# A change to a kernel

A Trainium2 kernel in raw Bass. Each change is traced through the code before it is run; then its result is given, and at the end why.

## The inputs

From the reference program:

~~~python
D_MODEL = 1024
BATCH = 1
SEQ = 256
DEPTH = 2
CTX_LEN = 256
GRID_W = 64
N_MIXERS = 2
N_MOD = 9
D_FF = 2816
S5_GROUP = 16
S5_GROUPS = D_MODEL // S5_GROUP
S5_STATE = 64
GDN_HEADS = 8
GDN_DK = D_MODEL // GDN_HEADS
GDN_DV = D_MODEL // GDN_HEADS
GDN_CONV = 5
GDN_CHUNK = 64
EPS = 1e-6
N_LAYERS_A = (DEPTH + 1) // 2
N_LAYERS_B = DEPTH // 2
kernel_name = "hybrid_s5_gdn_macaron_prefix_dit"
~~~

The reference program's inputs, by name, type and shape:

~~~text
x: float32 [1, 256, 1024]
c: float32 [1, 1024]
ctx: float32 [1, 256, 1024]
c_ctx: float32 [1024]
mod_w: float32 [2, 1024, 9216]
mod_b: float32 [2, 9216]
norm_g: float32 [2, 3, 1024]
ffn_w13: float32 [2, 2, 1024, 5632]
ffn_w2: float32 [2, 2, 2816, 1024]
s5_a_re: float32 [1, 2, 64, 64]
s5_a_im: float32 [1, 2, 64, 64]
s5_log_dt: float32 [1, 2, 64]
s5_b_re: float32 [1, 2, 64, 64, 16]
s5_b_im: float32 [1, 2, 64, 64, 16]
s5_c_re: float32 [1, 2, 64, 16, 64]
s5_c_im: float32 [1, 2, 64, 16, 64]
s5_d: float32 [1, 1024]
s5_glu_w: float32 [1, 1024, 2048]
s5_glu_b: float32 [1, 2048]
gdn_w_in: float32 [1, 1024, 4128]
gdn_conv_w: float32 [1, 5, 3072]
gdn_a_log: float32 [1, 2, 8]
gdn_dt_bias: float32 [1, 2, 8]
gdn_norm_g: float32 [1, 128]
gdn_w_out: float32 [1, 1024, 1024]
final_g: float32 [1024]
~~~

## The kernel

This version passes the check below. Parts that the changes do not touch are left out, as marked.

~~~python
from contextlib import ExitStack
import numpy as np
import concourse.bass as bass
from concourse import mybir
F32 = mybir.dt.float32
F32R = mybir.dt.float32r
ACT = mybir.ActivationFunctionType
ALU = mybir.AluOpType
P = 128
D = 1024
KT = D // P
CTX = 256
LAT = 256
T = CTX + LAT
FF = 2816
FT = FF // P
PARTS = [(0, 8), (8, 16), (16, FT)]
# ... lines 18 to 20 left out
ROWS = LAT // GRID_W
# ... lines 22 to 26 left out
L = 8
# ... lines 28 to 32 left out
H = 8
CH = 128
NCH = T // CH
SUB = CH // 2
def ffn_phases(f):
    return [one for p, (t0, t1) in enumerate(PARTS)
            for one in ((f"f{f}p{p}a", t1 - t0, BLK), (f"f{f}p{p}b", KT // 2, 2 * (t1 - t0) * P))]
PHASES = [*ffn_phases(0), ("glu", KT, BLK), *ffn_phases(1), *ffn_phases(2), ("gdn", 2 * H, BLK), ("wo", KT // 2, BLK),
          *ffn_phases(3)]
BASE = {}
_at = 0
for _n, _b, _c in PHASES:
    BASE[_n] = _at
# ... lines 46 to 59 left out
PE_GROUPS = 4
def mods_where(f, p):
    g = MODS_IN.get((f, p))
    return g is not None and g >= PE_GROUPS
CONSTS = ["mean", "one", "eye", "tri0", "tri1", "strict0", "strict1", "blocks", "joins", "m16"]
# ... lines 65 to 73 stand in the diff
SLOT_KIND = "".join(n[4] * b for n, b, _ in PHASES if n[:2] == "f0")
GATES_BEFORE = [SLOT_KIND[:j].count("a") for j in range(len(SLOT_KIND) + 1)]
TWO_PI = [6.28125, 0.0019350051879882812, 3.01991598196e-07]
PREP_ANGLE = 8
GATE_G = 10
def program(nc, A, out):
    ctx = ExitStack()
    with ctx:
# ... lines 82 to 84 left out
            return [sem(f"{name}{i}") for i in range(2)]
        def sb(name, shape, dt=F32, stack=None):
            return (stack or ctx).enter_context(nc.sbuf_tensor(name, shape, dt))
        x = sb("x", [P, KT, T])
        raw = sb("raw", [P, 2, BLK])
# ... lines 90 to 96 stand in the diff
        ng = sb("ng", [P, 2, 3, KT])
        fg = sb("fg", [P, KT])
        rstd = sb("rstd", [P, T])
        std = sb("std", [P, T])
        epst = sb("epst", [P, 1])
# ... lines 102 to 110 left out
        PS = ctx.enter_context(nc.psum_tensor("PS", [P, 8, 512], F32))
        def const(name):
            return consts[:, CONSTS.index(name), :]
        ffn = ExitStack()
        hidh = sb("hidh", [P, PARTS[0][1], T], F32R, ffn)
        hidl = sb("hidl", [P, PARTS[0][1], T], F32R, ffn)
# ... lines 117 to 121 left out
        gt = sb("gt", [P, 2, T], F32, ffn)
        hh = sb("hh", [P, KT, T], F32R, ffn)
        hl = sb("hl", [P, KT, T], F32R, ffn)
        ffn.close()
        nrm = ExitStack()
        tmp = sb("tmp", [P, KT, T], F32, nrm)
# ... lines 128 to 143 left out
        blk_done = pair("blk_done")
        sum_step = sem("sum_step")
        sq_ready = sem("sq_ready")
        ss_ready = sem("ss_ready")
        std_ready = sem("std_ready")
        rstd_ready = sem("rstd_ready")
        rstd_spread = sem("rstd_spread")
        rstd_kept = sem("rstd_kept")
        nt_ready = sem("nt_ready")
        hh_ready = sem("hh_ready")
        norm_done = sem("norm_done")
        sil_ready = pair("sil_ready")
        gt_ready = pair("gt_ready")
        hidh_ready = pair("hidh_ready")
        hid_ready = pair("hid_ready")
        x_ready = pair("x_ready")
# ... lines 160 to 162 left out
        def mm3(pe, dst, slot, c, xh, xl, first, last):
            w_h, w_l = whi[:, slot, c:c + P], wlo[:, slot, c:c + P]
            pe.matmul(dst, w_h, xh, start=first, stop=False)
            pe.matmul(dst, w_h, xl, start=False, stop=False)
            return pe.matmul(dst, w_l, xh, start=False, stop=last)
        def mm3_pair(pe, dsts, slot, cs, xh, xl, first, last):
            for part_, moving in enumerate((xh, xl, xh)):
                of = wlo if part_ == 2 else whi
# ... lines 171 to 176 stand in the diff
                sp.wait_ge(wlo_ready[half][s], 1 + use)
                sp.dma_start(raw[:, s, c], blk[:, c]).then_inc(raw_in[half][s], 16)
        def load_block(sp, name, j):
            load_halves(sp, name, j % 2, (BASE[name] + j) // 2, A["w_" + name][j])
        def load_blocks(sp, name, first=0, end=None):
            with sp.Fori(first, COUNT[name] // 2 if end is None else end) as i:
# ... lines 183 to 185 left out
        def weights_in(pe, half, s, use):
            pe.wait_ge(wlo_ready[half][s], 1 + use + 1)
        def split_hi(act, s, use):
            act.wait_ge(blk_done[s], 1 + use)
            for half in range(2):
# ... lines 191 to 203 stand in the diff
                split(eng, 1, u0 + i)
# ... lines 205 to 211 stand in the diff
                work(n - 1, 1)
        def halves(c0):
            return [w for w in range(2) if w * CTX >= c0]
        def cols(w):
            return slice(CTX * w, CTX * w + CTX)
        def part(t, k, w, turned):
            v = t[:, bass.ds(k, 1), cols(w)]
            if w and turned:
                return v.rearrange("p a (c r) -> p (a r) c", r=ROWS)
            return v.rearrange("p a (r c) -> p (a r) c", r=ROWS)
        def s5_part(k, w):
            return hS[:, k // 2, :, k % 2, KC * w:KC * w + KC]
        def natural_sk(t, k, w):
            return t[:, bass.ds(k, 1), cols(w)].rearrange("p a (k s) -> p (a s) k", s=L)
        def sums_bank(m):
            return 6 if m else 5
        def norm_act(act, m):
            if m:
                root_act(act, m)
            if m < len(NORMS):
                shift_act(act, m)
# ... lines 233 to 241 stand in the diff
                    act.activation(sq0[:, k, :], x[:, k, :], ACT.Square).then_inc(sq_ready, 1)
            act.wait_ge(ss_ready, m + 1)
            n = (T - c0) // 4
            act.activation(std[:, 0:n], PS[:, sums_bank(m), 0:n], ACT.Sqrt, bias=epst[:, 0:1]).then_inc(std_ready, 1)
        def keep_rstd(act, m):
            c0 = NORMS[m][2]
            act.wait_ge(nt_ready, pieces_before(m) + 2 * len(halves(c0)))
            act.activation(rstd[:, c0:T], PS[:, sums_bank(m), c0:T], ACT.Copy).then_inc(rstd_kept, 1)
        def kept_before(m):
            return sum(k != "s5" for _, _, _, k in NORMS[:m])
        def shift_act(act, m):
            layer, n, c0, feeds = NORMS[m]
            act.wait_ge(mods_ready, mods_done(layer, n, 0))
            b = pieces_before(m)
            if feeds == "s5":
                tables_stored(act)
                for k in range(KT):
                    for w in range(2):
                        act.wait_ge(nt_ready, b + 2 * k + w + 1)
                        shift = mods[:, layer, 3 * n * KT + k:3 * n * KT + k + 1, w:w + 1].rearrange("p a b -> p (a b)")
                        act.activation(s5_part(k, w), natural_sk(tmp, k, w), ACT.Identity, bias=shift).then_inc(hh_ready, 1)
# ... lines 263 to 265 left out
            def high_part(k):
                for j, w in enumerate(halves(c0)):
                    act.wait_ge(nt_ready, b + len(halves(c0)) * k + j + 1)
                    shift = mods[:, layer, bass.ds(3 * n * KT + k, 1), w:w + 1].rearrange("p a b -> p (a b)")
                    act.activation(part(hh, k, w, feeds == "gdn"), part(tmp, k, w, False), ACT.Identity,
                                   bias=shift).then_inc(hh_ready, 1)
            high_part(0)
            keep_rstd(act, m)
            with act.Fori(1, KT) as k:
                high_part(k)
        def norm_pe(pe, m):
            c0 = NORMS[m][2] if m < len(NORMS) else CTX
            if m:
                pe.wait_ge(sum_step, SUM_STEPS * m)
            n = (T - c0) // 4
            def sums(t, first, last_):
                for q in range(4):
                    last = pe.matmul(PS[32 * q:32 * q + 32, sums_bank(m), 0:n], const("mean")[:, 0:32], t[:, c0 + n * q:c0 + n * q + n],
                                     start=first, stop=last_, tile_position=(0, 32 * q))
                return last
            if m == 0:
                for k in range(KT):
                    pe.wait_ge(sq_ready, k + 1)
                    last = sums(sq0[:, k, :], k == 0, k == KT - 1)
# ... lines 290 to 297 stand in the diff
            pe.wait_ge(rstd_ready, m + 1)
# ... lines 299 to 305 stand in the diff
            def updated(q, n):
                pool.wait_ge(x_ready[q], u0 + n)
            def square(dst, dt):
                xv = x[:, bass.ds(dt, 1), c0:T].rearrange("p a t -> p (a t)")
# ... lines 310 to 336 stand in the diff
                        scalar=gs[:, layer, n, bass.ds(k, 1), w:w + 1].rearrange("p a b -> p (a b)"),
                        in1=rstd[:, cols(w)] if kept else PS[:, sums_bank(m), cols(w)],
                        op0=ALU.mult, op1=ALU.mult).then_inc(nt_ready, 1)
            def low_part(k):
                for j, w in enumerate(hs):
                    dve.wait_ge(hh_ready, b + len(hs) * k + j + 1)
                    dve.wait_ge(nt_ready, b + len(hs) * k + j + 1)
                    turned = feeds == "gdn"
                    dve.scalar_tensor_tensor(
# ... lines 346 to 352 stand in the diff
                    if k in (5, 7):
                        place_inputs(dve, (k - 5) // 2)
                return
# ... lines 356 to 361 stand in the diff
                low_part(k)
            low_part(KT - 1)
        def final_dve(dve):
# ... lines 365 to 382 stand in the diff
            return (g, PARTS[p][1] - PARTS[p][0]) if g else (None, 0)
        def ffn_pe(pe, f):
            c0, stage = NORMS[NORM_OF_FFN[f]][2], X_STAGE_OF_FFN[f]
            made = pieces_before(NORM_OF_FFN[f], ("ffn", "gdn"))
            for p, (t0, t1) in enumerate(PARTS):
# ... lines 388 to 411 stand in the diff
                            tables_room_pe(pe, BASE[b] + 2 * i + s)
                        weights_in(pe, 0, s, BASE[b] // 2 + i)
                        for q in range(2):
                            pe.wait_ge(x_ready[q], 1 + X_BEFORE[stage] + KT // 2 * p + 2 * i + s)
                            for k in range(n):
                                if n * q + k == HALF // P:
                                    weights_in(pe, 1, s, BASE[b] // 2 + i)
                                if s == 0 and q == 0 and k >= n - 2:
                                    pe.wait_ge(hid_ready[k % 2], 1 + pairs + n // 2)
                                last = mm3(pe, PS[:, 4 + q, c0:T], s, (n * q + k) * P, hidh[:, k, c0:T], hidl[:, k, c0:T],
# ... lines 422 to 424 left out
                                if g and 2 * i + s == (0 if hosts == KT else 2):
                                    mods_turn(pe, g)
                            else:
                                last.then_inc(blk_done[s], 1)
                        if g and hosts + 2 * i + s < KT:
# ... lines 430 to 436 stand in the diff
        def ffn_act(act, f):
            c0 = NORMS[NORM_OF_FFN[f]][2]
            for p, (t0, t1) in enumerate(PARTS):
                a, b, n = f"f{f}p{p}a", f"f{f}p{p}b", t1 - t0
                g, hosts = (None, 0) if mods_where(f, p) else mods_after(f, p)
                pairs = FT // 2 * f + t0 // 2
# ... lines 443 to 445 left out
                def silu(i, s):
                    act.wait_ge(blk_done[s], 1 + BASE[a] // 2 + i + 1)
                    act.wait_ge(hid_ready[s], 1 + pairs + i)
                    act.activation(gt[:, s, c0:T], PS[:, s, c0:T], ACT.Silu).then_inc(sil_ready[s], 1)
                    if f == 0:
                        tables_act(act, BASE[a] + 2 * i + s)
                def after_split(i, s):
                    if g and hosts < KT and (i, s) == (1, 0):
# ... lines 454 to 460 stand in the diff
        def ffn_dve(dve, f):
            c0 = NORMS[NORM_OF_FFN[f]][2]
            layer, n_ = NORMS[NORM_OF_FFN[f]][0:2]
            for p, (t0, t1) in enumerate(PARTS):
                a, b, n = f"f{f}p{p}a", f"f{f}p{p}b", t1 - t0
                g, hosts = mods_after(f, p)
                pairs = FT // 2 * f + t0 // 2
                def gate(i, s):
# ... lines 469 to 472 left out
                    dve.wait_ge(sil_ready[s], pairs + i + 1)
                    dve.tensor_tensor(gt[:, s, c0:T], gt[:, s, c0:T], PS[:, 2 + s, c0:T], ALU.mult).then_inc(gt_ready[s], 1)
                    if f == 0:
                        tables_dve(dve, BASE[a] + 2 * i + s)
                def update(i, s):
                    if not mods_where(f, p) and g and (i, s) == ((0, 0) if hosts == KT else (1, 0)):
                        mods_take(dve, g)
                    if p == 0 and g and (i, s) == (0, 0):
# ... lines 481 to 498 stand in the diff
                if order == "sk":
                    xv = xv.rearrange("p a (k s) -> p (a s) k", s=L)
                    pv = None
                elif order == "turned":
                    xv = xv.rearrange("p a (r c) -> p (a r) c", r=ROWS)
                    pv = PS[:, bank, 0:LAT].rearrange("p (c r) -> p r c", r=ROWS)
                else:
                    xv = xv.rearrange("p a t -> p (a t)")
                last = dve.scalar_tensor_tensor(
                    out=xv, in0=pv, scalar=hg[:, layer, n, bass.ds(dt, 1), w:w + 1].rearrange("p a b -> p (a b)"),
                    in1=xv, op0=ALU.mult, op1=ALU.add)
            return last
        def ffn_pool(pool, f):
            c0 = NORMS[NORM_OF_FFN[f]][2]
            for p, (t0, t1) in enumerate(PARTS):
                pairs = FT // 2 * f + t0 // 2
                if p:
                    pool.wait_ge(blk_done[1], 1 + BASE[f"f{f}p{p - 1}b"] // 2 + KT // 4)
                def low_parts(i):
                    for s in range(2):
                        pool.wait_ge(gt_ready[s], 1 + pairs + i + 1)
                        pool.tensor_copy(hidh[:, bass.ds(2 * i + s, 1), c0:T], gt[:, s:s + 1, c0:T]).then_inc(hidh_ready[s], 1)
                        pool.wait_ge(hidh_ready[s], pairs + i + 1)
                        pool.tensor_tensor(hidl[:, bass.ds(2 * i + s, 1), c0:T], gt[:, s:s + 1, c0:T],
                                           hidh[:, bass.ds(2 * i + s, 1), c0:T].bitcast(F32), ALU.subtract)\
# ... lines 524 to 526 left out
                loop(pool, (t1 - t0) // 2, f == 0, low_parts)
# ... lines 528 to 536 left out
        def mods_landed(eng, g, k):
            if g == 0 and MS <= k < 6:
                eng.wait_ge(mod0_in[k // 2 - 1], 32)
            else:
                eng.wait_ge(mod_in[k % MS], 16 * ((KT * (g - 1) + k) // MS + 3 if g else 1 + (k >= 6)))
        def mods_step(pe, g, k, bank):
            if k == 0 and g:
                pe.wait_ge(mod_rows, g)
            mods_landed(pe, g, k)
            weights = modw[:, k % MS, :] if g else first_group(k)
            for j in range(4):
                last = pe.matmul(PS[32 * j:32 * j + 32, bank, :], cvec[:, k, :], weights[:, 512 * j:512 * j + 512],
                                 start=k == 0, stop=k == KT - 1, tile_position=(0, 32 * j))
            last.then_inc(mod_used[k % MS], 1)
        def mods_rows(act, g, bank):
            act.wait_ge(mod_used[MS - 1], 1 + KT // MS * (g + 1))
            act.wait_ge(mod_turned, g)
            act.activation(rows[:, :], PS[:, bank, :], ACT.Copy).then_inc(mod_rows, 1)
        def mods_turn(pe, g):
# ... lines 556 to 559 left out
            for t in range(4):
                dst = PS[:, 6, 0:32].rearrange("p (j t w) -> p j t w", j=4, w=2)[:, :, t, :]
# ... lines 562 to 579 left out
        def mods_take(dve, g):
# ... lines 581 to 583 left out
            dve.tensor_tensor(vector, PS[:, 6, 0:32].rearrange("p (a w) -> p a w", w=2),
                              bias.unsqueeze(2).to_broadcast([P, 16, 2]), ALU.add).then_inc(mods_ready, 1)
            dve.wait_ge(mods_ready, (MODS_DONE[g - 1] if g else 1) + 1)
            mods_derived(dve, g)
        def mods_derived(dve, g):
            vector = mods[:, :, :, :].rearrange("p l a w -> p (l a) w")[:, 16 * g:16 * g + 16, :]
            for h_ in range(2):
                layer, n, kind = vector_kind(2 * g + h_)
                one = vector[:, KT * h_:KT * h_ + KT, :]
                if kind == 1:
                    dve.scalar_tensor_tensor(out=gs[:, layer, n, :, :], in0=one, scalar=1.0,
                                             in1=ng[:, layer, n, :].unsqueeze(2).to_broadcast([P, KT, 2]),
                                             op0=ALU.add, op1=ALU.mult).then_inc(mods_ready, 1)
                elif kind == 2:
                    dve.tensor_scalar(hg[:, layer, n, :, :], one, 1.0 if n == 1 else 0.5, None, ALU.mult).then_inc(mods_ready, 1)
# ... lines 599 to 634 left out
        U = sb("U", [P, G, NK], F32, s5st)
# ... lines 636 to 847 left out
        def bx_dve(dve, b, r):
# ... lines 849 to 852 left out
            for d in range(2):
# ... lines 854 to 856 left out
                dst = bx[:, r, d::2, :, :]
# ... lines 858 to 876 left out
        def cx_dve(dve, b, r):
# ... lines 878 to 881 left out
            for d in range(2):
                pr, pi = (powers(b, i, d, 0, L + 1, d == 1) for i in range(2))
                first = channels(cf[:, :, (0, 2)[r], :], d, L + 1)
                ci = channels(cf[:, :, 1, :], d, L + 1)
                dst = cx[:, r, d::2, :, :]
# ... lines 887 to 895 left out
        def banks_free(pe, j, turned, lags):
# ... lines 897 to 900 left out
            if SLOT_KIND[j:j + 2] == "ab":
                pe.wait_ge(gt_ready[0], 1 + GATES_BEFORE[j + 1] // 2)
            if SLOT_KIND[j:j + 2] == "aa":
                for q in range(2):
                    pe.wait_ge(x_ready[q], 1 + SLOT_KIND[:j].count("b"))
        def tables_pe(pe, j):
            for b in range(NB5):
                for r in range(2):
                    if j == TABLE_AT[b] + 2 + 2 * r:
                        banks = after_next_slot(j)
                        pe.wait_ge(bx_ready, 2 * b + r + 1)
                        banks_free(pe, j, 2 * b + r, b + r)
                        for q in range(2):
                            for i in range(4):
                                last = pe.transpose(PS[:, banks[q], i * P:(i + 1) * P],
                                                    bx[:, r, 4 * q + i, :, :].rearrange("p a b -> p (a b)"), const("eye"))
                            last.then_inc(bxT_ready, 1)
                if j == TABLE_AT[b] + 3:
                    banks_free(pe, j, 2 * b + 1, b)
                    z_pe(pe, b, after_next_slot(j)[0])
        def tables_room_pe(pe, j):
            for b in range(NB5):
                for r in range(2):
                    if j == TABLE_AT[b] + 2 + 2 * r + 2:
                        pe.wait_ge(vws_ready, 2 * (2 * b + r + 1))
                if j == TABLE_AT[b] + 5:
                    pe.wait_ge(zs_ready, b + 1)
# ... lines 928 to 964 left out
        def tables_stored(eng):
            eng.wait_ge(et_out, 16)
            eng.wait_ge(vw_out, 16 * 2 * NB5)
            eng.wait_ge(z_out, 16 * L * NB5)
            for r in range(2):
                eng.wait_ge(cx_out[r], 16 * NB5)
# ... lines 971 to 977 left out
        def s5_sp(sp):
            tables_stored(sp)
            for q in range(2):
                sp.wait_ge(x_ready[q], 1 + X_BEFORE[1])
# ... lines 982 to 1012 left out
        def keep_turned(act, n):
# ... lines 1014 to 1016 left out
            for w in range(2):
                act.wait_ge(turned_once, 2 * n + w + 1)
                act.activation(tq[n % 2].rearrange("p b a c -> p a b c")[:, 4 * w:4 * w + 4, :, :],
                               PS[:, bank + w, :].rearrange("p (a b c) -> p a b c", a=4, b=8), ACT.Copy).then_inc(turn_kept, 1)
# ... lines 1021 to 1027 left out
        def place_inputs(dve, p):
            for w in range(2):
                dve.wait_ge(turned_twice, 2 * p + w + 1)
                dst = U[:, 16 * p:16 * p + 16, :].rearrange("p (t g) k -> p g t k", t=2)[:, 4 * w:4 * w + 4, :, :]
                dve.tensor_copy(dst, PS[:, 2 * p + w, :].rearrange("p (g t k) -> p g t k", g=4, t=2)).then_inc(U_ready, 1)
        def scan_order(t, d):
            return t if d == 0 else t.rearrange("p (a j) -> p a j", a=2)[:, :, ::-1]
        def s5_pe(pe):
# ... lines 1036 to 1049 left out
            def outputs(c):
                s = c % 2
                def dst(pr, g2):
# ... lines 1053 to 1082 left out
            def first(p):
                pe.wait_ge(hh_ready, pieces_before(1) + 4 * p + 4)
# ... lines 1085 to 1113 left out
            last.then_inc(blk_done[0], 1)
# ... lines 1115 to 1130 left out
        def s5_dve(dve):
# ... lines 1132 to 1136 left out
            def low_parts(q):
                for k in (2 * q, 2 * q + 1):
                    dve.wait_ge(zh_ready, k + 1)
                    dve.tensor_tensor(hl[:, k, :].rearrange("p (s c) -> p s c", s=L), hS[:, q, :, k % 2, :],
                                      hh[:, k, :].bitcast(F32).rearrange("p (s c) -> p s c", s=L), ALU.subtract).then_inc(zl_ready, 1)
            dve.wait_ge(nt_ready, pieces_before(2))
            for b in range(NB5):
# ... lines 1144 to 1154 left out
                step(dve.tensor_tensor(vi, ta[:, :, :], vi, ALU.add))
# ... lines 1156 to 1159 left out
                for r in range(2):
                    last = dve.tensor_tensor_scan(gr[s][:, r, :], mult, PS[:, 2 * s + 1 - r, :], 0.0, ALU.mult, ALU.add)
# ... lines 1162 to 1171 left out
            def glu(i, s):
                dt = 2 * i + s
                dve.wait_ge(sig_ready[s], i + 1)
                dve.scalar_tensor_tensor(out=gt[:, s, :], in0=PS[:, s, :], scalar=glub[:, 0, bass.ds(dt, 1)],
                                         in1=gt[:, s, :], op0=ALU.add, op1=ALU.mult).then_inc(glu_ready[s], 1)
                dve.wait_ge(glu_ready[s], 1 + i + 1)
                for w in range(2):
                    xv = x[:, bass.ds(dt, 1), cols(w)].rearrange("p a (k s) -> p (a s) k", s=L)
                    last = dve.scalar_tensor_tensor(
                        out=xv, in0=gt[:, s, :].rearrange("p (s k) -> p s k", s=L)[:, :, KC * w:KC * w + KC],
# ... lines 1182 to 1188 stand in the diff
            tables_stored(pool)
            pool.memset(Hs[:, :, :, :, 0:1].rearrange("p a b c d -> p (a b c) d"), 0.0).then_inc(H_zero, 1)
            pool.memset(mlS[:, :, :, 0:1].rearrange("p a b c -> p (a b) c"), 0.0).then_inc(H_zero, 1)
            for b in range(NB5):
                s = b % 2
# ... lines 1194 to 1199 left out
                for a, c, e, f, dst, op in ((gre, ec, gim, es, hre, ALU.subtract), (gre, es, gim, ec, him, ALU.add)):
# ... lines 1201 to 1204 left out
                    pool.tensor_tensor(dst, tc[:, :, :], td[:, :, :], op).then_inc(q_step, 1)
# ... lines 1206 to 1208 left out
        def s5_act(act):
            def gelu(q):
# ... lines 1211 to 1214 left out
                for k in (2 * q, 2 * q + 1):
                    act.activation(hh[:, k, :].rearrange("p (s c) -> p s c", s=L), hS[:, q, :, k % 2, :], ACT.Copy).then_inc(zh_ready, 1)
            def decays(b):
                if b >= 2:
                    act.wait_ge(g_ready, 2 * (b - 1))
                act.activation(mlS[:, b % 2, :, 1:NK], m8[:, 8 * b:8 * b + 8].unsqueeze(2).to_broadcast([P, 8, NK - 1]), ACT.Copy)\
# ... lines 1221 to 1224 left out
            for b in range(NB5):
# ... lines 1226 to 1233 left out
                act.activation(Yt[:, :, b % 2, :].rearrange("p (r g) k -> p r g k", g=2), y, ACT.Copy).then_inc(Yt_ready, 1)
            keep_turned(act, KT - 1)
            gelu(KT // 2 - 1)
            def gate(i, s):
                act.wait_ge(blk_done[s], 1 + BASE["glu"] // 2 + i + 1)
                act.wait_ge(x_ready[s], 1 + X_BEFORE[1] + i)
                act.activation(gt[:, s, :], PS[:, 2 + s, :], ACT.Sigmoid, bias=glub[:, 1, bass.ds(2 * i + s, 1)]).then_inc(sig_ready[s], 1)
            blocks(act, "glu", split_hi, gate)
        def glu_pe(pe):
            def block(i, s):
# ... lines 1244 to 1250 left out
                last.then_inc(blk_done[s], 1)
# ... lines 1252 to 1287 left out
        S = sb("S", [P, 2, CH], F32, gst)
# ... lines 1289 to 1322 left out
        def need(eng, name, h, n):
            eng.wait_ge(gs_[name], PER[name] * h + n)
# ... lines 1325 to 1357 left out
        def gates_split_act(act):
            act.wait_ge(gp_in, 16 * 4)
            act.activation(gwx[:, :, 0:4 * H], gwa[:, :, :], ACT.Copy).then_inc(gba_ready, 1)
# ... lines 1361 to 1369 left out
        def decays_act(act):
# ... lines 1371 to 1376 left out
            for r in range(2):
                act.activation(gcr[32 * r:32 * r + 32, :], PS[32 * r:32 * r + 32, 5, :], ACT.Copy).then_inc(rows_high, 1)
# ... lines 1379 to 1430 left out
        def project_pe(pe, h, s, n0, n1, meets_norm=False):
            c0 = (0, CTX)[s]
            for n in range(n0, n1):
# ... lines 1434 to 1438 left out
                if meets_norm and n % 6 == 0:
                    pe.wait_ge(norm_done, pieces_before(4, ("ffn", "gdn")) + 2 * (k + 1))
                last = pe.matmul(PS[:, 2 * s + i, 0:T - c0], (whi, whi, wlo)[part_][:, s, (2 * k + i) * P:(2 * k + i + 1) * P],
                                 (hh, hl, hh)[part_][:, k, c0:T], start=n < 2, stop=n >= 6 * KT - 2)
                if n == 6 * KT - 1:
                    last.then_inc(blk_done[s], 1)
        def gdn_pe(pe):
# ... lines 1446 to 1458 left out
            def decays(h, banks):
                for d in range(2):
                    dst = PS[:, banks[d], :]
# ... lines 1462 to 1473 left out
            def prepare(h):
                k, q, ahead = ck[h % 2], cq[h % 2], h + 1 < H
# ... lines 1476 to 1573 left out
            def mix(s, ab, k):
                w, of = slice((2 * k + ab) * P, (2 * k + ab + 1) * P), PS[:, 2 * ab + s, 0:LAT]
# ... lines 1576 to 1578 left out
            def mix_first(s, n0, n1):
                for n in range(n0, n1):
                    k, part_, ab = n // 6, n % 6 // 2, n % 2
                    if n == 0:
                        weights_in(pe, 0, s, BASE["wo"] // 2)
                        for q in range(2):
                            pe.wait_ge(x_ready[q], X_BEFORE[4] + s)
# ... lines 1586 to 1591 left out
            def chain(h):
                kf, qf = (t[:, :, :].rearrange("p a t -> p (a t)") for t in (ck[h % 2], cq[h % 2]))
                at_ = [0]
                def beside(n):
                    end = min(at_[0] + n, 6 * KT)
# ... lines 1597 to 1651 left out
            for s in range(2):
                for ab in range(2):
                    last = mix(s, ab, KT - 1)
                last.then_inc(blk_done[s], 1)
            for s in range(2):
                for half in range(2):
                    weights_in(pe, half, s, BASE["wo"] // 2 + 1)
                for ab in range(2):
                    pe.wait_ge(x_ready[ab], 1 + X_BEFORE[4] + 2 + s - 1)
                    for k in range(KT):
                        last = mix(s, ab, k)
                last.then_inc(blk_done[s], 1)
        def gdn_act(act):
            u0 = BASE["gdn"] // 2
            def split_half(s, use, half):
                c = slice(HALF * half, HALF * half + HALF)
                if half == 0:
                    act.wait_ge(blk_done[s], 1 + use)
                act.wait_ge(raw_in[half][s], 16 * use + 16)
                act.activation(whi[:, s, c], raw[:, s, c], ACT.Copy).then_inc(whi_ready[half][s], 1)
            def take_kv(h):
                act.wait_ge(blk_done[0], 1 + u0 + h + 1)
                for bank, t in ((0, pk), (1, pv)):
                    told(act.activation(t[:, :, 2:CTX + 2], PS[:, bank, :].rearrange("p (a t) -> p a t", a=2), ACT.Copy), "pc")
            def take_qz(h):
                act.wait_ge(blk_done[1], 1 + u0 + h + 1)
# ... lines 1678 to 1681 left out
            def silu(h, j):
# ... lines 1683 to 1773 left out
            act.activation(eyer[:, :], const("eye"), ACT.Copy).then_inc(rows_high, 1)
            act.activation(selr[:, :], const("m16")[:, 0:2 * H], ACT.Copy).then_inc(rows_high, 1)
            act.wait_ge(gate_mm, 1)
            act.activation(grow[0:64, :, :].rearrange("p c t -> p (c t)"), PS[0:64, 7, :], ACT.Copy).then_inc(gate_rows, 1)
# ... lines 1778 to 1801 left out
        def gdn_dve(dve):
            u0 = BASE["gdn"] // 2
# ... lines 1804 to 1815 left out
            def split_piece(s, use, n):
                c = slice(HALF // 2 * n, HALF // 2 * (n + 1))
                if n % 2 == 0:
                    dve.wait_ge(whi_ready[n // 2][s], use + 1)
# ... lines 1820 to 1877 left out
            def invert(h):
                ahead = list(conv_steps(h + 1))[:10] if h + 1 < H else []
# ... lines 1880 to 1932 left out
                                told(dve.tensor_copy(S[:, d, :], PS[:, 4 + d, chunk(2)]), "S")
# ... lines 1934 to 1950 left out
            for t in (pk, pv, pq):
                dve.memset(t[:, :, 0:2], 0.0).then_inc(zeros, 1)
                dve.memset(t[:, :, CTX + 2:CTX + 4], 0.0).then_inc(zeros, 1)
            split_lo(dve, 0, u0 + 1)
            first = list(conv_steps(0))
            dve.wait_ge(zeros, 6)
            for one in first[:5]:
                conv(0, *one)
            dve.memset(gcpad[:, :, :], 0.0).then_inc(zeros, 1)
            for d in range(2):
                dve.memset(XX[sub(1 - d), d, :, sub(d)], 0.0)
                dve.tensor_scalar(maskr[:, d, :], const(f"tri{d}"), 1e30, -1e30, ALU.mult, ALU.add).then_inc(rows_low, 1)
# ... lines 1963 to 1965 left out
            def conv_values():
                for one in first[5:10]:
                    conv(0, *one)
            gates_dve(dve, conv_values)
            for one in first[10:]:
                conv(0, *one)
            decays_dve(dve)
            split_lo(dve, 1, u0 + 1)
# ... lines 1974 to 1979 left out
                    prepare(h + 1)
            output_scaled(H - 1)
            output_gated(H - 1, 4)
            def update(i, s):
# ... lines 1984 to 1989 stand in the diff
            split_lo(dve, 1, u1 + 1)
            update(0, 1)
            split_lo(dve, 0, u1 + 2)
            update(1, 0)
            update(1, 1)
        def gdn_pool(pool):
# ... lines 1996 to 2000 left out
            for h in range(H):
                for d in range(2):
                    need(pool, "bt", h, d + 1)
                    told(pool.tensor_tensor(X[:, d, :, :], BT[:, d, :, :], eye_sub.unsqueeze(1).to_broadcast([P, NCH, SUB]), ALU.add), "x0")
# ... lines 2005 to 2008 left out
        def prime(eng, *sems):
            for group in sems:
                for one in group:
                    eng.sem_inc(one, 1)
        @block.sync
        def _(sp):
# ... lines 2015 to 2017 left out
            def load_both(name, g, k0, end):
                for j in range(COUNT[name]):
                    if name == "f1p0a" and j == 2:
                        for q in range(2):
                            sp.wait_ge(x_ready[q], 1 + X_BEFORE[2])
# ... lines 2023 to 2031 left out
            for dst, src in ((x[:, :, :], A["x"]), (consts[:, :, :], A["consts"]), (ng[:, :, :, :], A["norm_g"]), (fg[:, :], A["final_g"]),
                             (modb[:, :, :], A["mod_b"]), (sd[:, :], A["s5_d"]), (glub[:, :, :], A["glu_b"])):
                sp.dma_start(dst, src).then_inc(par_in, 16)
# ... lines 2035 to 2043 left out
            for name, _, _ in PHASES:
# ... lines 2045 to 2048 left out
                elif name == "gdn":
                    load_blocks(sp, name, 0, 1)
                    for s in range(2):
                        sp.wait_ge(x_ready[s], 1 + X_BEFORE[4])
                    for dst, src in ((gwa[:, :, :], A["g_w"]), (convw[:, :, :, :], A["g_conv"]), (gpar[:, :, :], A["g_par"]), (gng[:, :], A["g_ng"])):
                        sp.dma_start(dst, src).then_inc(gp_in, 16)
# ... lines 2055 to 2060 left out
            if "final" in STAGES:
                sp.wait_ge(fin_ready, KT)
                sp.dma_start(out, tmp[:, :, CTX:T]).then_inc(out_done, 16)
            else:
                for q in range(2):
                    sp.wait_ge(x_ready[q], 1 + X_BEFORE[len(NORMS)])
# ... lines 2067 to 2119 left out
        def _(dve):
            prime(dve, *wlo_ready, gt_ready, x_ready, glu_ready)
            dve.memset(epst[:, :], EPS).then_inc(mods_ready, 1)
# ... lines 2123 to 2135 left out
                gdn_dve(dve)
                norm_dve(dve, 5)
                ffn_dve(dve, 3)
            if "final" in STAGES:
                final_dve(dve)
# ... lines 2141 to 2146 stand in the diff
                s5_pool(pool)
                squares_pool(pool, 2)
                ffn_pool(pool, 1)
            if "gdn" in STAGES:
                squares_pool(pool, 3)
# ... lines 2152 to 2158 left out
def constants():
# ... lines 2160 to 2170 left out
    made = {"mean": np.full((P, P), 1.0 / D), "one": np.ones((P, P)), "eye": r == c,
            "tri0": r <= c, "tri1": r >= c, "strict0": r < c, "strict1": r > c, "blocks": inner,
            "joins": np.concatenate(joins, axis=1), "m16": (r % C16 == c) | (r % 32 == c - SUB)}
    return np.stack([np.asarray(made[n], np.float32) for n in CONSTS], axis=1)
# ... lines 2175 to 2202 left out
def layout(inputs):
    I = {n: np.asarray(v) for n, v in inputs.items()}
# ... lines 2205 to 2214 left out
    for f in range(4):
        w13, w2 = I["ffn_w13"][f // 2, f % 2], I["ffn_w2"][f // 2, f % 2]
        up = weight_blocks(w13, [[j, FT + j] for j in range(FT)])
# ... lines 2218 to 2237 left out
~~~

## The check

Each version is built for the chip and then run in the instruction-level simulator with its race detector on. The run must end, and the outputs must be finite and agree with the reference within bounds. A version can fail by a data race, a semaphore race, a deadlock, NaN or inf, wrong values, a read of memory that it has not written, or a refusal by the build. The simulator fills memory that was never written with NaN and refuses most reads of bytes that still belong to an earlier tile.

## Change 1, to the kernel above

~~~diff
--- before.py
+++ after.py
@@ -65,9 +65,11 @@
 NORMS = [(0, 0, 0, "ffn"), (0, 1, 0, "s5"), (0, 2, 0, "ffn"), (1, 0, 0, "ffn"), (1, 1, 0, "gdn"), (1, 2, CTX, "ffn")]
 NORM_OF_FFN = [0, 2, 3, 5]
 X_STAGE_OF_FFN = [0, 2, 3, 5]
+NORM_BEHIND_FFN = [1, 3, 4, 6]
 X_UPDATES = [len(PARTS) * KT // 2 if k == "ffn" else KT // 2 for _, _, _, k in NORMS]
 X_BEFORE = [sum(X_UPDATES[:m]) for m in range(len(NORMS) + 1)]
-SUM_STEPS = 1 + 2 * (KT - 2)
+SUM_STEPS = 1 + 2 * (KT - 3)
+FFN_AHEAD = {2: "f1p0a", 3: "f2p0a", 5: "f3p0a"}
 PIECES = [(2 if c0 == 0 else 1) * KT for _, _, c0, _ in NORMS]
 def pieces_before(m, of=("ffn", "s5", "gdn")):
     return sum(p for p, (_, _, _, k) in zip(PIECES[:m], NORMS[:m]) if k in of)
@@ -90,7 +92,7 @@
         whi = sb("whi", [P, 2, BLK], F32R)
         wlo = sb("wlo", [P, 2, BLK], F32R)
         consts = sb("consts", [P, len(CONSTS), P])
-        sb("consts_end", [P, 2, P])
+        end = sb("consts_end", [P, 2, P])
         mods = sb("mods", [P, 2, NMOD * KT, 2])
         gs = sb("gs", [P, 2, 3, KT, 2])
         hg = sb("hg", [P, 2, 3, KT, 2])
@@ -171,6 +173,13 @@
                 for dst, c in zip(dsts, cs):
                     ended = pe.matmul(dst, of[:, slot, c:c + P], moving, start=first and part_ == 0, stop=last and part_ == 2)
             return ended
+        def mm3_pair_low_last(pe, dsts, slot, cs, xh, xl, low, first, last):
+            for of, moving in ((whi, xh), (wlo, xh), (whi, xl)):
+                if moving is xl and low:
+                    pe.wait_ge(norm_done, low)
+                for dst, c in zip(dsts, cs):
+                    ended = pe.matmul(dst, of[:, slot, c:c + P], moving, start=first and of is whi and moving is xh, stop=last and moving is xl)
+            return ended
         def load_halves(sp, name, s, use, blk):
             for half in range(2):
                 c = slice(HALF * half, min(HALF * half + HALF, COLS[name]))
@@ -191,13 +200,13 @@
                 c = slice(HALF * half, HALF * half + HALF)
                 act.wait_ge(raw_in[half][s], 16 * use + 16)
                 act.activation(whi[:, s, c], raw[:, s, c], ACT.Copy).then_inc(whi_ready[half][s], 1)
-        def split_lo(dve, s, use):
-            for half in range(2):
+        def split_lo(dve, s, use, parts=(0, 1)):
+            for half in parts:
                 c = slice(HALF * half, HALF * half + HALF)
                 dve.wait_ge(whi_ready[half][s], use + 1)
                 dve.tensor_tensor(wlo[:, s, c], raw[:, s, c], whi[:, s, c].bitcast(F32), ALU.subtract)\
                     .then_inc(wlo_ready[half][s], 1)
-        def blocks(eng, name, split, work, written_out=None):
+        def blocks(eng, name, split, work, written_out=None, ahead=False):
             n, u0 = COUNT[name] // 2, BASE[name] // 2
             whole = n - (BASE[name] + COUNT[name] == BLOCKS)
             def one(i):
@@ -205,7 +214,11 @@
                 work(i, 0)
                 split(eng, 0, u0 + i + 1)
                 work(i, 1)
-            loop(eng, whole, written_out, one)
+            if ahead:
+                work(0, 0)
+                split(eng, 0, u0 + 1)
+                work(0, 1)
+            loop(eng, whole, written_out, one, int(ahead))
             if whole < n:
                 split(eng, 1, u0 + n - 1)
                 work(n - 1, 0)
@@ -233,9 +246,9 @@
         def root_act(act, m):
             c0 = NORMS[m][2] if m < len(NORMS) else CTX
             if m:
-                for q in range(2):
-                    act.wait_ge(x_ready[q], 1 + X_BEFORE[m])
-                act.activation(tmp[:, KT - 1, c0:T], x[:, KT - 1, c0:T], ACT.Square).then_inc(sq_ready, 1)
+                act.activation(end[:, 0, 0:1], epst[:, 0:1], ACT.Sqrt)
+                if m in FFN_AHEAD:
+                    split_hi(act, 1, BASE[FFN_AHEAD[m]] // 2)
             else:
                 act.wait_ge(par_in, 16 * NPAR)
                 for k in range(KT):
@@ -290,8 +303,10 @@
                 last.then_inc(ss_ready, 1)
                 return
             sums(std, True, False)
-            pe.wait_ge(sq_ready, KT + m)
-            sums(tmp[:, KT - 1, :], False, True).then_inc(ss_ready, 1)
+            for q in range(2):
+                pe.wait_ge(sq_ready, KT + 2 * (m - 1) + q + 1)
+                last = sums(tmp[:, KT - 2 + q, :], False, q == 1)
+            last.then_inc(ss_ready, 1)
         def spread_pe(pe, m):
             c0 = NORMS[m][2] if m < len(NORMS) else CTX
             n = (T - c0) // 4
@@ -299,7 +314,8 @@
             for q in range(4):
                 last = pe.matmul(PS[:, sums_bank(m), c0 + n * q:c0 + n * q + n], const("eye")[:, 32 * q:32 * q + 1].to_broadcast([P, P]),
                                  rstd[:, 0:n], start=True, stop=True)
-            last.then_inc(rstd_spread, 1)
+                if q % 2:
+                    last.then_inc(rstd_spread, 1)
         def squares_pool(pool, m):
             c0 = NORMS[m][2] if m < len(NORMS) else CTX
             u0 = 1 + X_BEFORE[m] - KT // 2
@@ -310,27 +326,40 @@
                 pool.tensor_tensor(dst[:, c0:T], xv, xv, ALU.mult).then_inc(sum_step, 1)
             updated(0, 1)
             square(std, 0)
-            with pool.Fori(0, KT // 2 - 1) as i:
+            def add(i, q):
+                updated(1 - q, i + 1 + q)
+                square(rstd, 2 * i + 1 + q)
+                pool.wait_ge(sum_step, SUM_STEPS * (m - 1) + 4 * i + 2 * q + 2)
+                pool.tensor_tensor(std[:, c0:T], std[:, c0:T], rstd[:, c0:T], ALU.add).then_inc(sum_step, 1)
+                pool.wait_ge(sum_step, SUM_STEPS * (m - 1) + 4 * i + 2 * q + 3)
+            with pool.Fori(0, KT // 2 - 2) as i:
                 for q in range(2):
-                    updated(1 - q, i + 1 + q)
-                    square(rstd, 2 * i + 1 + q)
-                    pool.wait_ge(sum_step, SUM_STEPS * (m - 1) + 4 * i + 2 * q + 2)
-                    pool.tensor_tensor(std[:, c0:T], std[:, c0:T], rstd[:, c0:T], ALU.add).then_inc(sum_step, 1)
-                    pool.wait_ge(sum_step, SUM_STEPS * (m - 1) + 4 * i + 2 * q + 3)
+                    add(i, q)
+            add(KT // 2 - 2, 0)
+        def square_last(dve, m, q):
+            c0 = NORMS[m][2] if m < len(NORMS) else CTX
+            dve.wait_ge(x_ready[q], 1 + X_BEFORE[m])
+            xv = x[:, KT - 2 + q, c0:T]
+            dve.tensor_tensor(tmp[:, KT - 2 + q, c0:T], xv, xv, ALU.mult).then_inc(sq_ready, 1)
         def norm_dve(dve, m):
             layer, n, c0, feeds = NORMS[m]
             hs = halves(c0)
+            if m in FFN_AHEAD:
+                split_lo(dve, 1, BASE[FFN_AHEAD[m]] // 2, (0,))
             dve.wait_ge(std_ready, m + 1)
             dve.reciprocal(rstd[:, 0:(T - c0) // 4], std[:, 0:(T - c0) // 4]).then_inc(rstd_ready, 1)
+            if m in FFN_AHEAD:
+                split_lo(dve, 1, BASE[FFN_AHEAD[m]] // 2, (1,))
             if m == 0:
                 for j in range(5):
                     squared_into(dve, ep[:, 0, j + 1, :], ep[:, 1, j + 1, :], ep[:, 0, j, :], ep[:, 1, j, :], ett[:, 0:64])
-                split_lo(dve, 0, 0)
                 mods_take(dve, 0)
             dve.wait_ge(mods_ready, mods_done(layer, n, 1))
             b = pieces_before(m)
             def scale(k, kept=True):
                 for w in hs:
+                    if not kept and k == 0:
+                        dve.wait_ge(rstd_spread, 2 * m + w + 1)
                     dve.scalar_tensor_tensor(
                         out=tmp[:, bass.ds(k, 1), cols(w)].rearrange("p a t -> p (a t)"),
                         in0=x[:, bass.ds(k, 1), cols(w)].rearrange("p a t -> p (a t)"),
@@ -346,7 +375,6 @@
                         out=part(hl, k, w, turned), in0=part(tmp, k, w, False),
                         scalar=mods[:, layer, bass.ds(3 * n * KT + k, 1), w:w + 1].rearrange("p a b -> p (a b)"),
                         in1=part(hh, k, w, turned).bitcast(F32), op0=ALU.add, op1=ALU.subtract).then_inc(norm_done, 1)
-            dve.wait_ge(rstd_spread, m + 1)
             if feeds == "s5":
                 for k in range(KT):
                     scale(k, False)
@@ -356,6 +384,8 @@
             scale(0, False)
             scale(1, False)
             low_part(0)
+            if m == 0:
+                split_lo(dve, 0, 0, (1,))
             dve.wait_ge(rstd_kept, kept_before(m) + 1)
             with dve.Fori(1, KT - 1) as k:
                 scale(k + 1)
@@ -365,18 +395,18 @@
             m = len(NORMS)
             dve.wait_ge(std_ready, m + 1)
             dve.reciprocal(rstd[:, 0:(T - CTX) // 4], std[:, 0:(T - CTX) // 4]).then_inc(rstd_ready, 1)
-            dve.wait_ge(rstd_spread, m + 1)
+            dve.wait_ge(rstd_spread, 2 * m + 2)
             with dve.Fori(0, KT) as k:
                 dve.scalar_tensor_tensor(
                     out=tmp[:, bass.ds(k, 1), CTX:T].rearrange("p a t -> p (a t)"),
                     in0=x[:, bass.ds(k, 1), CTX:T].rearrange("p a t -> p (a t)"), scalar=fg[:, bass.ds(k, 1)],
                     in1=PS[:, sums_bank(m), CTX:T], op0=ALU.mult, op1=ALU.mult).then_inc(fin_ready, 1)
-        def loop(eng, n, written_out, body):
+        def loop(eng, n, written_out, body, first=0):
             if written_out:
-                for i in range(n):
+                for i in range(first, n):
                     body(i)
             else:
-                with eng.Fori(0, n) as i:
+                with eng.Fori(first, n) as i:
                     body(i)
         def mods_after(f, p):
             g = MODS_IN.get((f, p))
@@ -388,24 +418,42 @@
                 a, b, n = f"f{f}p{p}a", f"f{f}p{p}b", t1 - t0
                 g, hosts = (None, 0) if mods_where(f, p) else mods_after(f, p)
                 pairs = FT // 2 * f + t0 // 2
+                def up_tile(i, s, k, meets_norm):
+                    if k == KT // 2:
+                        weights_in(pe, 1, s, BASE[a] // 2 + i)
+                    low = 0
+                    if meets_norm:
+                        pe.wait_ge(hh_ready, pieces_before(NORM_OF_FFN[f]) + len(halves(c0)) * (k + 1))
+                        low = made + len(halves(c0)) * (k + 1)
+                    return mm3_pair_low_last(pe, (PS[:, s, c0:T], PS[:, 2 + s, c0:T]), s, (2 * k * P, (2 * k + 1) * P),
+                                             hh[:, k, c0:T], hl[:, k, c0:T], low, k == 0, k == KT - 1)
+                def up_begins(i, s):
+                    if f == 0:
+                        tables_room_pe(pe, BASE[a] + 2 * i + s)
+                    weights_in(pe, 0, s, BASE[a] // 2 + i)
+                    pe.wait_ge(gt_ready[s], 1 + pairs + i)
+                def up_ends(i, s, last):
+                    last.then_inc(blk_done[s], 1)
+                    if g:
+                        mods_step(pe, g, 2 * i + s, 7)
+                    if f == 0:
+                        tables_pe(pe, BASE[a] + 2 * i + s)
                 def up(i):
                     for s in range(2):
-                        if f == 0:
-                            tables_room_pe(pe, BASE[a] + 2 * i + s)
-                        weights_in(pe, 0, s, BASE[a] // 2 + i)
-                        pe.wait_ge(gt_ready[s], 1 + pairs + i)
+                        up_begins(i, s)
                         for k in range(KT):
-                            if k == KT // 2:
-                                weights_in(pe, 1, s, BASE[a] // 2 + i)
-                            if p == 0 and s == 0:
-                                pe.wait_ge(norm_done, made + len(halves(c0)) * (k + 1))
-                            last = mm3_pair(pe, (PS[:, s, c0:T], PS[:, 2 + s, c0:T]), s, (2 * k * P, (2 * k + 1) * P),
-                                            hh[:, k, c0:T], hl[:, k, c0:T], k == 0, k == KT - 1)
-                        last.then_inc(blk_done[s], 1)
-                        if g:
-                            mods_step(pe, g, 2 * i + s, 7)
-                        if f == 0:
-                            tables_pe(pe, BASE[a] + 2 * i + s)
+                            last = up_tile(i, s, k, p == 0 and s == 0 and f == 0)
+                        up_ends(i, s, last)
+                def up_both():
+                    for s in range(2):
+                        up_begins(0, s)
+                    for k in range(KT // 2):
+                        for s in range(2):
+                            up_tile(0, s, k, s == 0)
+                    for s in range(2):
+                        for k in range(KT // 2, KT):
+                            last = up_tile(0, s, k, s == 0)
+                        up_ends(0, s, last)
                 def down(i):
                     for s in range(2):
                         if f == 0:
@@ -430,7 +478,10 @@
                             mods_step(pe, g, hosts + 2 * i + s, 7)
                         if f == 0:
                             tables_pe(pe, BASE[b] + 2 * i + s)
-                loop(pe, n // 2, g, up)
+                ahead = p == 0 and f > 0
+                if ahead:
+                    up_both()
+                loop(pe, n // 2, g, up, int(ahead))
                 for s in range(2):
                     pe.wait_ge(hid_ready[s], pairs + n // 2)
                 loop(pe, KT // 4, g, down)
@@ -454,7 +505,7 @@
                         mods_rows(act, g, 7)
                     if f == 0:
                         tables_act(act, BASE[b] + 2 * i + s)
-                blocks(act, a, split_hi, silu, g)
+                blocks(act, a, split_hi, silu, g, p == 0 and f > 0)
                 if g and hosts == KT:
                     mods_rows(act, g, 7)
                 blocks(act, b, split_hi, after_split, g)
@@ -481,18 +532,23 @@
                         dve.wait_ge(mods_ready, mods_done(layer, n_, 2))
                     dve.wait_ge(acc_even, KT // 2 * (len(PARTS) * f + p) + 2 * i + s + 1)
                     add_to_x(dve, layer, n_, 4 * i + 2 * s, c0, 4, None).then_inc(x_ready[0], 1)
+                    last_slot = p == len(PARTS) - 1 and (i, s) == (1, 1)
+                    if last_slot:
+                        square_last(dve, NORM_BEHIND_FFN[f], 0)
                     if f == 0:
                         tables_first_dve(dve, BASE[b] + 2 * i + s)
                     if mods_where(f, p) and s == 0 and hosts + i < KT:
                         mods_dve(dve, g, hosts + i)
                     dve.wait_ge(blk_done[s], 1 + BASE[b] // 2 + i + 1)
                     add_to_x(dve, layer, n_, 4 * i + 2 * s + 1, c0, 5, None).then_inc(x_ready[1], 1)
+                    if last_slot:
+                        square_last(dve, NORM_BEHIND_FFN[f], 1)
                     if f == 0:
                         tables_dve(dve, BASE[b] + 2 * i + s)
-                blocks(dve, a, split_lo, gate, g)
+                blocks(dve, a, split_lo, gate, g, p == 0 and f > 0)
                 if p == 0 and not g:
                     dve.wait_ge(mods_ready, mods_done(layer, n_, 2))
-                blocks(dve, b, split_lo, update, g)
+                blocks(dve, b, split_lo, update, g or p == len(PARTS) - 1)
         def add_to_x(dve, layer, n, dt, c0, bank, order):
             for w in halves(c0):
                 xv, pv = x[:, bass.ds(dt, 1), cols(w)], PS[:, bank, cols(w)]
@@ -1182,7 +1238,9 @@
                         scalar=hg[:, 0, 1, bass.ds(dt, 1), w:w + 1].rearrange("p a b -> p (a b)"), in1=xv,
                         op0=ALU.mult, op1=ALU.add)
                 last.then_inc(x_ready[s], 1)
-            blocks(dve, "glu", split_lo, glu)
+                if i == KT // 2 - 1:
+                    square_last(dve, 2, s)
+            blocks(dve, "glu", split_lo, glu, True)
         def s5_pool(pool):
             m = 0
             pool.wait_ge(hh_ready, pieces_before(2))
@@ -1984,6 +2042,8 @@
                 for ab in range(2):
                     dve.wait_ge(blk_done[s], 1 + BASE["wo"] // 2 + i + 1)
                     add_to_x(dve, 1, 1, 2 * (2 * i + s) + ab, CTX, 2 * ab + s, "turned").then_inc(x_ready[ab], 1)
+                    if (i, s) == (1, 1):
+                        square_last(dve, 5, ab)
             u1 = BASE["wo"] // 2
             split_lo(dve, 0, u1 + 1)
             update(0, 0)
@@ -2141,6 +2201,7 @@
         @block.gpsimd
         def _(pool):
             prime(pool, hid_ready)
+            split_lo(pool, 0, 0, (0,))
             ffn_pool(pool, 0)
             if "s5" in STAGES:
                 squares_pool(pool, 1)
~~~

### Trace

1. Hunks, in the diff's order.
   - `NORM_BEHIND_FFN`, `SUM_STEPS` 13 to 11, `FFN_AHEAD`: constants only.
   - `end` names the `consts_end` buffer.
   - `mm3_pair_low_last`: new product order, with a `norm_done` wait before `xl`.
   - `split_lo` takes `parts`; `blocks` and `loop` take `ahead` and `first`: `wlo`, `wlo_ready`.
   - `root_act`: a dummy Sqrt into `end` and an early `split_hi` of slot 1; the `x_ready` waits and the Square are gone.
   - `norm_pe`: two tail squares, `tmp` tiles 6 and 7, `sq_ready`.
   - `spread_pe`: `rstd_spread` now rises twice per norm.
   - `squares_pool`: tiles 0 to 5 only. `square_last`: DVE squares into `tmp`.
   - `norm_dve`, `final_dve`: split waits on `rstd_spread`, moved splits.
   - `ffn_pe`: `up_both`. `ffn_act`, `ffn_dve`: the first slot-1 split moves out, tail squares are added.
   - glu and wo updates call `square_last`; Pool splits slot 0, half 0 at the start.

2. Does the Pool count meet `SUM_STEPS`? One square of tile 0 gives 1. `Fori(0, 2)` with two `q` gives 4 adds of 2 steps, reaching 9. `add(2, 0)` squares tile 5 (step 10, waits 8+0+2 = 10), adds (11), and waits 11. SUM_STEPS = 1 + 2*5 = 11. In a middle trip, i=1, q=1, the wait is 4+2+2 = 8, and the steps are 1+6+1 = 8. For tile 5, `updated(1, 3)` is the third odd update. The counts agree.

3. Does `sq_ready` agree? Norm 0 leaves 8. Norm 1 waits for 9 and 10, norm 6 for 19 and 20. `square_last` is called twice per norm: m = 1, 3, 4, 6 behind the FFNs, m = 2 in glu, m = 5 in wo. Both go out on DVE in order q=0, q=1. Each waits `x_ready[q]` at 1 + X_BEFORE[m], which the update just issued raises. Start is True on `std`, neither on tile 6, stop on tile 7. This closes.

4. Does `square_last` hit live bytes? `tmp` heads the `nrm` stack opened after `ffn.close()`, so it lies where `hidh` lies: 8 tiles of T in both. The last part is (16, 22), n = 6, so PE reads `hidh` tiles 0 to 5 while DVE writes tiles 6 and 7. These were last used in part 1, whose `blk_done` DVE has already passed. In wo, update(1,1) waits for the last `blk_done[1]`, after both `ab` products. In glu the printed waits put it behind block 6, or 7, which needed all of `hh`; some s5 buffers there are left out. No overlap shows.

5. Is `(i, s) == (1, 1)` ever tested on a loop register? `last_slot` tests `p == len(PARTS) - 1` first, and that phase is now written out by `g or p == len(PARTS) - 1`. Glu passes True. For f3p2b, `whole` is 1 and `work(n - 1, 1)` has i = 1. All are Python integers.

6. Is the slot-1 split made exactly once? For m = 2, 3, 5, ACT splits slot 1 with use BASE/2, after `blk_done[1] >= 1+use`. DVE takes half 0 before `std_ready` and half 1 after the reciprocal. `blocks` with ahead then does work(0,0), split(0,u0+1), work(0,1), and loops from 1. The order from i = 1 is unchanged. SP loads that slot on `wlo_ready` at 1+use, given by earlier splits. The mod loads near f1p0a are left out. No cycle shows.

7. Pool's `split_lo(pool, 0, 0, (0,))` waits `whi_ready[0][0] >= 1`, and subtracts SBUF operands, legal for Pool. DVE's prime gives `wlo_ready[0][0]` 1 and Pool gives 2. Pool's increment follows `raw_in`, whose load waited for the prime. DVE's next increment, 3, follows ACT's split behind `blk_done[0] >= 2`, which follows PE's wait for 2. The increments are ordered. Half 1 comes from DVE after `low_part(0)`, before PE's k = 4 wait can pass; DVE's wait there needs only `whi_ready[1][0]`.

8. `up_both`: for k = 0 to 3, slot 0 then slot 1; then k = 4 to 7 per slot. Banks are 0/2 and 1/3. Slot 0 waits `hh_ready` per tile and `norm_done` before `hl`; slot 1 follows on the same queue. With f = 3, one half per tile gives `made + k + 1`. `moving is xl` compares the same object. Sound. The dummy Sqrt reads `epst`, set before norm 0, and writes `end`, which no printed line reads.

9. Now the spread. PE writes four strips, `PS[:, sums_bank(m), c0 + n * q:...]`, each with all 128 output partitions. For m = 0: n = 128, bank 5, columns 0-127, 128-255, 256-383, 384-511. `if q % 2: last.then_inc(rstd_spread, 1)` raises the semaphore after q=1 to 1 and after q=3 to 2. Formerly it rose only after q=3.

10. DVE, in `scale(0, False)`, waits `rstd_spread >= 2*0 + 0 + 1 = 1` for w = 0 and then reads `PS[:, 5, cols(0)]`, columns 0-255. At that moment the q=2 and q=3 matmuls may still be writing columns 256-511 of bank 5. Does some other wait hold DVE? The waits ahead of it are `std_ready`, mods and the split; all can be met before or independently of q=3. The second wait, for 2, stands only before w = 1. Disjoint columns do not help: the Trainium skill's PSUM page says TensorE writing and VectorE reading one bank in one 32-partition quadrant at the same time is a collision, whichever columns they touch, and asks for guards by bank and quadrant.

11. Does it hold for other norms? m = 1 in bank 6: DVE waits 3, PE reaches 3 after q=1, 4 after q=3: the same exposure. m = 2, 3 and 4 also have c0 = 0. For m = 5 only w = 1 is scaled, waiting 12, after all strips. `final_dve` waits 14, also after all. The passing order elsewhere keeps engines off one bank: `keep_rstd` waits for both unkept scales before ACT reads it. So five norms carry unordered accesses to one bank.

12. Weighing: counts, weights hand-off, `tmp` reuse and the early splits all close on printed lines. The first fault to be met is in norm 0: a VectorE read of bank 5 released by q=1 with two TensorE writes to that bank left unordered. The values themselves would be right, so nothing else should fail before it. The forecast is a PSUM bank conflict, with a remaining chance that the check compares bytes only.

Verdict before the run: it fails with a data race (chance of passing: 27 in 100).

### Result

The version failed with a data race.

~~~text
PsumBankConflict: PSUM bank conflict (core 0): DVE READ(PS) and the earlier PE WRITE(PS) both use PSUM bank 6, partitions 0-31, and nothing orders them: the earlier instruction is PE instruction #2036 and engine DVE is only synchronized with PE instructions through #2034.
Prior Instruction I-5969 :  PE Matmult out=[dt.float32@PS_set+3456:[[4096, 128], [1, 128]]] in=[dt.float32@rstd_set:[[512, 128], [1, 128]], dt.float32@consts_set+352:[[1280, 128], [0, 128]]] start_tensor_calc=True stop_tensor_calc=True tile_size=(128, 128) tile_position=(0, 0)  update:S[rstd_spread]++1
Current Instruction I-15212 : DVE TensorScalarPtr wait:S[rstd_spread]>=3 out=[dt.float32@tmp_set:[[4096, 128], [1, 256]]] in=[dt.float32@x_set:[[4096, 128], [1, 256]], dt.float32@gs_set+16:[[96, 128], [1, 1]], dt.float32@PS_set+3072:[[4096, 128], [1, 256]]] op0=AluOpType.mult reverse0=False op1=AluOpType.mult reverse1=False apply_transpose=False is_tensor_scalar_addr=False is_scalar_tensor_tensor=True is_tensor_tensor_scan=False negate_second_output=False  update:S[nt_ready]++1
~~~

## Trying a fix

Steps 9 to 11 found this fault. The message names step 11's norm 1: DVE I-15212 waits `rstd_spread` >= 3 and reads columns 0-255 of bank 6, while PE #2036, I-5969, is the q=3 strip at column 384; DVE is synchronized only through #2034, q=1.

~~~diff
--- before.py
+++ after.py
@@ -360,5 +360,5 @@
                 for w in hs:
                     if not kept and k == 0:
-                        dve.wait_ge(rstd_spread, 2 * m + w + 1)
+                        dve.wait_ge(rstd_spread, 2 * m + 2)
                     dve.scalar_tensor_tensor(
                         out=tmp[:, bass.ds(k, 1), cols(w)].rearrange("p a t -> p (a t)"),
~~~

Each norm raises `rstd_spread` twice, so `2 * m + 2` is reached only at q=3, and DVE then reads a bank whose four strips are all written. PE raises both counts in queue order, and no work before q=3 needs this DVE read, so no deadlock or semaphore race should follow. `keep_rstd` still waits for the unkept scales. The remaining risk is a fault behind norm 1, chiefly tail squares in `tmp` during glu or wo, whose neighbouring buffers are partly left out. Chance of passing: 80 in 100.

The patched version passed the check.

The pass confirms that waiting for both increments orders PE's strips before DVE's read; it was not run on a chip. The patch cures the fault. It gives up the overlap of the w=0 scaling with strips q=2 and q=3, so the q=1 increment releases nothing by itself. One increment after q=3, with waits for `m + 1` in `norm_dve` and `final_dve`, would do the same. The change's other hunks passed together; none was tested alone.

## Why change 1 failed

The rule that decides the case is the one on the Trainium skill's PSUM page: a TensorE write and a VectorE read need ordering per bank and quadrant, not per address, so disjoint columns do not separate them. Before the change, the single increment of `rstd_spread` after the last strip and DVE's wait for `m + 1` ahead of all scaling protected this read.

A chip would be exposed too: the page reports an error status and mostly wrong read data when such accesses overlap. No chip run was made.

The trace in hindsight. The forecast was right. Steps 9 and 10 decided it: the early increment, the wait for the first half, and one bank under both.

Step 12 is false in "The first fault to be met is in norm 0": the reported pair is norm 1, bank 6, wait 3. Its "The values themselves would be right" can hold in the simulator only: on a chip a read that collides with a TensorE write mostly returns wrong data, although the columns it asks for are already written.

Step 10 is unsupported in "all can be met before or independently of q=3". For m=0, `mods_take(dve, 0)` stands before the scale and its wait on `mod_turned` is left out. Likely it orders DVE behind later PE work, since norm 0 was not reported. Step 10 is also false in naming "the split" among the waits ahead of that read at m=0: change 1 removed `split_lo(dve, 0, 0)` from there, its half 1 now follows `low_part(0)`, and 0 is not in `FFN_AHEAD`.

The "five norms" of step 11 then rests on the same guess. The run shows m=1; m=2 to 4 have the same code, but the failing run stopped before them, and the patched version no longer has the early wait.

The failing run settles step 12's doubt: the check goes by bank, not by bytes. The patched version's pass also shows no further fault behind norm 1.

To carry over. When one completion increment on a PSUM result is split so that a reader can start on the first part, check whether the parts still being written share a bank and quadrant with the part read. Also check, for each use of the shared code, whether other waits on the reader already cover them.
